# A change to a kernel

A Trainium2 kernel in raw Bass. Each change is traced through the code before it is run; then its result is given, and at the end why.

## The inputs

From the reference program:

~~~python
D_MODEL = 2048
BATCH = 1
SEQ = 256
DEPTH = 2
N_MIXERS = 2
N_S5 = (DEPTH + 1) // 2
N_DSA = DEPTH // 2
S5_GROUP = 16
S5_GROUPS = D_MODEL // S5_GROUP
S5_STATE = 64
DT_MIN = 0.001
DT_MAX = 0.1
N_HEADS = 16
HEAD_DIM = D_MODEL // N_HEADS
IDX_HEADS = 16
IDX_DIM = 64
TOPK_MAX = 256
Q_BLOCK = 128
ROPE_THETA = 10000.0
DSA_IN = 3 * D_MODEL + IDX_HEADS * IDX_DIM + IDX_HEADS + IDX_DIM
D_FF = ((8 * D_MODEL // 3 + 255) // 256) * 256
ALPHA = (2.0 * DEPTH) ** 0.25
BETA = (8.0 * DEPTH) ** -0.25
LN_EPS = 1e-5
kernel_name = "hybrid_s5_dsa_deepnorm_adaln"
_drawn_inputs = setup_inputs
def setup_inputs(seed: int = 0) -> dict:
    key = jax.random.key(seed)
    ks = jax.random.split(key, 24)
    f32 = jnp.float32
    D = D_MODEL
    def nrm(k, shape, scale):
        return jax.random.normal(k, shape, f32) * scale
    x = nrm(ks[0], (BATCH, SEQ, D), 1.0)
    c = nrm(ks[1], (BATCH, D), 1.0)
    positions = (jax.random.randint(ks[2], (BATCH, 1), 0, 4096) + jnp.arange(SEQ)[None, :]).astype(jnp.int32)
    ada_w = nrm(ks[3], (DEPTH, D, 6 * D), 0.1 * D ** -0.5)
    ada_b = nrm(ks[4], (DEPTH, 6 * D), 0.01)
    ln_g = 1.0 + nrm(ks[5], (DEPTH, 2, D), 0.02)
    ln_b = nrm(ks[6], (DEPTH, 2, D), 0.02)
    s5_in_w = nrm(ks[7], (N_S5, D, D), D ** -0.5)
    n_idx = jnp.arange(S5_STATE, dtype=f32)
    s5_a_re = -0.5 * jnp.exp(nrm(ks[8], (N_S5, S5_GROUPS, S5_STATE), 0.05))
    s5_a_im = math.pi * n_idx + nrm(ks[9], (N_S5, S5_GROUPS, S5_STATE), 0.05)
    s5_log_dt = jax.random.uniform(ks[10], (N_S5, S5_GROUPS), f32, math.log(DT_MIN), math.log(DT_MAX))
    s5_b_re = nrm(ks[11], (N_S5, S5_GROUPS, S5_STATE, S5_GROUP), (2 * S5_GROUP) ** -0.5)
    s5_b_im = nrm(ks[12], (N_S5, S5_GROUPS, S5_STATE, S5_GROUP), (2 * S5_GROUP) ** -0.5)
    s5_c_re = nrm(ks[13], (N_S5, S5_GROUPS, S5_GROUP, S5_STATE), S5_STATE ** -0.5)
    s5_c_im = nrm(ks[14], (N_S5, S5_GROUPS, S5_GROUP, S5_STATE), S5_STATE ** -0.5)
    s5_d = nrm(ks[15], (N_S5, D), 1.0)
    s5_glu_w = nrm(ks[16], (N_S5, D, 2 * D), D ** -0.5)
    s5_glu_w = s5_glu_w.at[:, :, :D].multiply(BETA)
    s5_glu_b = nrm(ks[17], (N_S5, 2 * D), 0.01)
    dsa_in_w = nrm(ks[18], (N_DSA, D, DSA_IN), D ** -0.5)
    dsa_out_w = nrm(ks[19], (N_DSA, D, D), BETA * D ** -0.5)
    ffn_w_in = nrm(ks[20], (DEPTH, D, 2 * D_FF), D ** -0.5)
    ffn_w_out = nrm(ks[21], (DEPTH, D_FF, D), BETA * D_FF ** -0.5)
    return {"x": x, "c": c, "positions": positions, "ada_w": ada_w, "ada_b": ada_b,
            "ln_g": ln_g, "ln_b": ln_b, "s5_in_w": s5_in_w, "s5_a_re": s5_a_re, "s5_a_im": s5_a_im,
            "s5_log_dt": s5_log_dt, "s5_b_re": s5_b_re, "s5_b_im": s5_b_im, "s5_c_re": s5_c_re,
            "s5_c_im": s5_c_im, "s5_d": s5_d, "s5_glu_w": s5_glu_w, "s5_glu_b": s5_glu_b,
            "dsa_in_w": dsa_in_w, "dsa_out_w": dsa_out_w, "ffn_w_in": ffn_w_in, "ffn_w_out": ffn_w_out}
def setup_inputs(seed=0):
    import zlib
    import numpy as np
    out = dict(_drawn_inputs(seed))
    spreads = {}
    factors = {'ada_b': 4.95,
     's5_a_re': 64.0,
     's5_a_im': 36.584,
     's5_log_dt': 37.856,
     's5_b_re': 48.496,
     's5_b_im': 51.208,
     's5_c_re': 49.584,
     's5_c_im': 49.576,
     's5_glu_b': 8.0}
    for name, (base, spread) in spreads.items():
        noise = np.random.default_rng([zlib.crc32(name.encode()), seed]).standard_normal(out[name].shape)
        drawn = base * np.exp(spread * noise) if base else spread * noise
        out[name] = __import__('jax').numpy.asarray(drawn.astype(out[name].dtype))
    for name, factor in factors.items():
        out[name] = (out[name] * factor).astype(out[name].dtype)
    return out
~~~

## The kernel

This version passes the check below. Parts that the changes do not touch are left out, as marked.

~~~python
from contextlib import ExitStack
import numpy as np
import concourse.bass as bass
from concourse import mybir
F32 = mybir.dt.float32
F32R = mybir.dt.float32r
I32 = mybir.dt.int32
ALU = mybir.AluOpType
ACT = mybir.ActivationFunctionType
AXX = mybir.AxisListType.X
ds = bass.ds
P = 128
SEQ = 256
TOK = SEQ // P
D = 2048
KT = D // P
# ... lines 17 to 29 left out
NB = 512
UK = 2
KEY_K = 8
KEY_W = IDX_HEADS + IDX_DIM
RING = 4
CW = 1024
HALVES = D // CW
AW = 512
AU = D // P
VUNITS = HALVES * AU
FRONT = 2 * VUNITS
# ... lines 41 to 47 stand in the diff
G = D // AW
STREAM = [(0, 0, 3 * D, None, 2 * KT), (G, 0, 5 * D, 1, None), (2 * G, 1, 2 * D, 0, None), (3 * G, 1, 0, None, 4 * KT),
          (5 * G, 1, 3 * D, None, 6 * KT), (7 * G, 1, 5 * D, 1, None)]
# ... lines 51 to 53 left out
PIECES = ((0, 0), (1, 0), (0, HALF), (1, HALF))
# ... lines 55 to 65 left out
    for at, dim in ((0, HD), (HD // 2, IDX_DIM)):
# ... lines 67 to 75 left out
def build(nc, x, c, positions, ada_w, ada_b, ln_g, ln_b, s5_in_w, s5_a_re, s5_a_im, s5_log_dt, s5_b_re, s5_b_im,
          s5_c_re, s5_c_im, s5_d, s5_glu_w, s5_glu_b, dsa_in_w, dsa_out_w, ffn_w_in, ffn_w_out, consts, out):
    ctx = ExitStack()
    with ctx:
# ... lines 80 to 93 left out
        ctx.enter_context(nc.sbuf_tensor("slab", [P, top[0] // 4], F32))
        def at(name, where, shape, dtype=F32, plus=0):
            return nc.alloc_sbuf_tensor_at(name, shape, dtype, offset=base + MAP[where] + plus)
# ... lines 97 to 107 left out
        grow = at("grow", "growA", [P, 2 * D])
        ada_raw = at("ada_raw", "ada_raw", [P, ARING, AW])
        ada_acc = at("ada_acc", "ada_acc", [P, 2, AW])
        brow = at("brow", "brow", [P, AW])
        acc_hi = at("acc_hi", "brow", [P, AW], F32R, plus=2 * K)
        diagonal = at("diagonal", "brow", [P, AW // P, P], plus=2 * K)
# ... lines 114 to 120 stand in the diff
        gate_bias = at("gate_bias", "stgB", [P, NB], plus=2 * K)
        lnrow = at("lnrow", "lnrow", [P, 2, 2, NB])
        glub = at("glub", "lnrow", [P, 2, NB])
        stg = [at("stgA", "stgA", [P, TOK, NB]), at("stgB", "stgB", [P, TOK, NB])]
# ... lines 125 to 210 left out
        PS = [ctx.enter_context(nc.psum_tensor("psA", [P, TOK, NB], F32)),
              ctx.enter_context(nc.psum_tensor("psB", [P, TOK, NB], F32))]
        T = ctx.enter_context(nc.psum_tensor("psT", [P, 2, NB], F32))
        M = ctx.enter_context(nc.psum_tensor("psM", [P, 2, NB], F32))
        keys = M[:, 0, SEQ:2 * SEQ].rearrange("p (t c) -> p t c", t=TOK)
        def sem(name):
            return ctx.enter_context(nc.semaphore(name))
        w_landed = [sem(f"w_landed{n}") for n in range(RING)]
        w_hi_ready, w_lo_ready, w_used = sem("w_hi_ready"), sem("w_lo_ready"), sem("w_used")
# ... lines 220 to 222 left out
        ada_used, brow_landed, chunk_summed, chunk_stored = (sem("ada_used"), sem("brow_landed"), sem("chunk_summed"),
                                                          sem("chunk_stored"))
        col_landed = [sem(f"col_landed{n}") for n in range(CRING)]
        rows_read, rows_turned, cols_added = sem("rows_read"), sem("rows_turned"), sem("cols_added")
        col_used, bias_landed, bias_ready = sem("col_used"), sem("bias_landed"), sem("bias_ready")
        ps_free = [sem("psA_free"), sem("psB_free")]
        T_full, T_hi, T_free = sem("T_full"), sem("T_hi"), sem("T_free")
        rope_ready, rows_landed, row_used = sem("rope_ready"), [sem("rows_landed0"), sem("rows_landed1")], sem("row_used")
        glub_landed, sigmoid_done = sem("glub_landed"), sem("sigmoid_done")
        xn_ready, scale_ready, h_hi, h_ready = sem("xn_ready"), sem("scale_ready"), sem("h_hi"), sem("h_ready")
        var_ready, std_ready = sem("var_ready"), sem("std_ready")
        gained, half_full, last_landed = sem("gained"), sem("half_full"), sem("last_landed")
        dve = sem("dve")
        const_ready, constants = sem("const_ready"), sem("constants")
        x_landed, in_landed, b_landed, cm_landed = sem("x_landed"), sem("in_landed"), sem("b_landed"), sem("cm_landed")
        pe_prep, act_prep, dve_prep = sem("pe_prep"), sem("act_prep"), sem("dve_prep")
        lam_ready, lam_turned, lam_spread, cmask_ready = sem("lam_ready"), sem("lam_turned"), sem("lam_spread"), sem("cmask_ready")
        c_turned, c_stored, bbar_ready, bbar_turned = sem("c_turned"), sem("c_stored"), sem("bbar_ready"), sem("bbar_turned")
# ... lines 241 to 246 stand in the diff
        diag_ready, x_scaled = sem("diag_ready"), sem("x_scaled")
        gbias_landed, gate_ready, gate_full, gate_done = sem("gbias_landed"), sem("gate_ready"), sem("gate_full"), sem("gate_done")
        idx_full, idx_relu, idx_read = sem("idx_full"), sem("idx_relu"), sem("idx_read")
        key_raw, key_turned = sem("key_raw"), sem("key_turned")
        lg_read = sem("lg_read")
        lg_full, lg_ready, exp_done, p_ready, pT_full, pT_ready, o_full, o_hi, o_ready = (
            sem("lg_full"), sem("lg_ready"), sem("exp_done"), sem("p_ready"), sem("pT_full"), sem("pT_ready"),
            sem("o_full"), sem("o_hi"), sem("o_ready"))
        out_ready, out_landed = sem("out_ready"), sem("out_landed")
        class Run:
            def __init__(self, kind, n, w, col, row=0, units=KT // UK, layer=0, part=0, ada=(), dense=None, before=None):
                self.kind, self.n, self.w, self.row, self.units = kind, n, w, row, units
                self.col = col
                self.step = 2 * NB if col[1] - col[0] == NB else NB
                self.layer, self.part, self.before = layer, part, before
                self.ada, self.dense = list(ada), dense
# ... lines 263 to 269 stand in the diff
        for layer in range(DEPTH):
            if layer == 1:
                runs += [Run("rope", 4, dsa_in_w[0], (0, NB), layer=1, dense=(22, 3, 4, 19), before="ln"),
                         Run("idx", 1, dsa_in_w[0], (3 * D, 3 * D + NB), layer=1, ada=[(0, 1, 25)]),
                         Run("ki", 1, dsa_in_w[0], (3 * D + IDX_HEADS * IDX_DIM, 0), units=KT // KEY_K, layer=1),
                         Run("v", 2, dsa_in_w[0], (2 * D, 2 * D + NB), layer=1, dense=(26, 1, 6, 0)),
                         Run("z", 2, dsa_out_w[0], (0, NB), layer=1, part=2, ada=[(0, 1, 27)], before="attention")]
            done = 0
            for part, n in enumerate(parts):
                ada = [[[(1, 4, 5)], [], []], [[(1, 4, 28)], [], []]][layer][part]
                dense = [[None, (10, 5, 5, 0), (17, 4, 5, 0)], [None, None, None]][layer][part]
                z_ada = [[[(0, 2, 8)], [(0, 2, 15)], []], [[(0, 1, 31)], [], []]][layer][part]
                runs += [Run("ff", n, ffn_w_in[layer], (done * NB, D_FF + done * NB), layer=layer, part=part, ada=ada,
                             dense=dense, before="ln" if part == 0 else None),
# ... lines 284 to 291 left out
        unit = turn = hs = aT_parts = norms = 0
# ... lines 293 to 311 left out
        UNITS, TURNS, NORMS = unit, turn, norms
        AHEAD = RING - 1
        def splits_last(r):
            return r is runs[-1] or runs[runs.index(r) + 1].before == "ln"
        def whole(r, i, s):
            return r is glu and i + s == 0
# ... lines 318 to 324 left out
        for r in runs:
            for i in range(r.n):
                for n in range(r.per):
# ... lines 328 to 331 left out
                    slot = min(range(2 * RING if split(r, i, n // r.units) else RING), key=lambda k: (held[k], -k))
# ... lines 333 to 348 left out
        def filled_to(r):
            return r.unit + r.n * r.per if r is s5_in or splits_last(r) else UNITS
# ... lines 351 to 362 left out
        def ada_units(r, i, n):
            if r.dense:
                return [(r.dense[0] + c, k) for c, k in ada_spread(r, i, n)]
            q = chunk_of(r, i)
            return [(q, k) for k in ada_at(n, r.per)] if q is not None else []
        def ada_ended(r, i, n, later):
            if r.dense:
                at_ = i * r.per + n - later
                return [r.dense[0] + c for c, k in ada_spread(r, 0, at_) if k == AU - 1] if at_ >= 0 else []
            q = chunk_of(r, i)
            return [q] if q is not None and n == r.per - 5 + later else []
        def col_place(a):
            if a < FRONT:
                half, n = divmod(a, VUNITS)
                return n % 2, n // 2, half
            v, n = divmod(a, VUNITS)
# ... lines 379 to 386 stand in the diff
        def col_tile(a):
            n = col_slot(a)[0]
            return col_raw[0][:, n] if n < RING else col_raw[n // 2 - 1][:, n % 2]
        def col_tenant(a):
            return max((b for b in range(a) if col_slots[b] == col_slots[a]), default=-1)
        def glu_after(n):
# ... lines 393 to 399 stand in the diff
        def heads_by(step):
            first = min(max(3 * (step - WEIGH_AT), 0), IDX_HEADS)
# ... lines 402 to 419 left out
        def closing(r, i):
            if i:
                return r, i - 1
            before = runs.index(r) - 1
# ... lines 424 to 427 left out
            last = closing(r, i)
            return last if last and n == (READ_AT if last[0] is key_run else 3) else None
# ... lines 430 to 437 stand in the diff
        block = ctx.enter_context(nc.Block())
        @block.sync
        def _(sp):
            sp.dma_start(cst[:], consts).then_inc(in_landed, 16)
            sp.dma_start(cdn[0:KT], c.rearrange("b (t p) -> (b t) p", p=P)).then_inc(in_landed, 16)
            sp.dma_start(cdn[KT:2 * KT], s5_d.rearrange("b (t p) -> (b t) p", p=P)).then_inc(in_landed, 16)
            sp.dma_start(parn[0:64], ln_g.rearrange("i j (t p) -> (i j t) p", p=P)).then_inc(in_landed, 16)
            sp.dma_start(parn[64:128], ln_b.rearrange("i j (t p) -> (i j t) p", p=P)).then_inc(in_landed, 16)
            sp.dma_start(a_re[:], s5_a_re[0]).then_inc(in_landed, 16)
            sp.dma_start(a_im[:], s5_a_im[0]).then_inc(in_landed, 16)
            sp.dma_start(ldt[:], s5_log_dt[0].rearrange("(g o) -> g o", o=1)).then_inc(in_landed, 16)
            for row, c0 in ((0, 0), (32, 3 * D)):
                for layer in range(DEPTH):
                    sp.dma_start(biasn[64 * layer + row:64 * layer + row + 32],
                                 ada_b[layer, c0:c0 + 2 * D].rearrange("(a p) -> a p", p=P)).then_inc(bias_landed, 16)
            sp.dma_start(pos_i[:], positions.rearrange("b (a p) -> p (b a)", p=P), allow_slow_non_contiguous=True).then_inc(in_landed, 16)
# ... lines 454 to 461 stand in the diff
            def col_unit(a):
                v, k, half = col_place(a)
                c0 = (D, 0, 2 * D, 4 * D, 3 * D)[v] + half * CW
                if col_tenant(a) >= 0:
# ... lines 466 to 476 stand in the diff
                                 r.w[row:row + KEY_K * P, col:col + KEY_W].rearrange("(k p) n -> p k n", p=P)
                                 ).then_inc(w_landed[slot], 16)
                    return
                row = r.row + k * UK * P
                sp.dma_start(w_raw[:, slot], r.w[row:row + UK * P, col:col + NB].rearrange("(k p) n -> p k n", p=P)
                             ).then_inc(w_landed[slot], 16)
# ... lines 483 to 486 left out
            sp.dma_start(Bnat[0][:], s5_b_re[0]).then_inc(b_landed, 16)
            sp.dma_start(Bnat[1][:], s5_b_im[0]).then_inc(b_landed, 16)
            for a in range(MIXED):
                col_unit(a)
                if a == 3:
                    for ri, src in ((0, s5_c_re), (1, s5_c_im)):
# ... lines 493 to 499 stand in the diff
                    sp.wait_ge(w_lo_ready, n - RING + 1)
# ... lines 501 to 506 stand in the diff
                        m = a - FRONT
# ... lines 508 to 517 stand in the diff
                        if whole(r, i, n // r.units):
# ... lines 519 to 532 stand in the diff
                                    sp.wait_ge(w_used, product(r, 0, 0))
                                ada_unit(q_, k)
                        if q is not None:
                            if i == 1 and n == 0 and r.before == "ln":
                                sp.wait_ge(w_used, product(r, 0, 0))
# ... lines 538 to 540 left out
            for n in range(4 * TOK):
                t, chunk = divmod(n, 4)
                sp.wait_ge(out_ready, n + 1)
                sp.dma_start(out.rearrange("b (a p) d -> p (b a) d", p=P)[:, t, chunk * NB:(chunk + 1) * NB],
                             xz[:, t, chunk * NB:(chunk + 1) * NB]).then_inc(out_landed, 16)
            sp.wait_ge(out_landed, 16 * 4 * TOK)
# ... lines 547 to 614 left out
        def _(act):
            sent = [0]
            def hi_unit(u):
                act.wait_ge(w_landed[u % RING], ((rounded(u) - 1) // RING + 1) * 16)
                if tenants[u] >= 0:
                    act.wait_ge(w_used, tenants[u] + 1)
                elif slots[u] >= RING:
                    act.wait_ge(s5_done, 8)
                if key_run.unit <= u < key_run.unit + key_run.per:
                    nc.scalar.activation(key_flat(high(u)), key_flat(w_raw[:, u % RING]), ACT.Copy).then_inc(w_hi_ready, 1)
                else:
                    nc.scalar.activation(high(u), w_raw[:, u % RING], ACT.Copy).then_inc(w_hi_ready, 1)
                sent[0] = u + 1
            def hi_to(place, most, end):
                for u in ready_at(sent[0], place, most, end):
                    hi_unit(u)
# ... lines 631 to 664 left out
            def make_h(g):
                act.wait_ge(scale_ready, g // 2 + 1)
                act.wait_ge(T_full, s5_in.hturn + g + 1)
                if g >= 2:
                    act.wait_ge(h_ready, s5_in.h0 + g - 1)
                for j in range(4):
                    k = 4 * g + j
                    ins = nc.scalar.activation(staged[g % 2][:, j], T[:].rearrange("p a (b t) -> p (a b) t", t=SEQ)[:, j],
                                               ACT.Identity, scale=scol[:, k:k + 1], bias=bcol[:, k:k + 1])
                ins.then_inc(T_free, 1)
            def h_high(g):
                act.wait_ge(T_free, s5_in.hturn + g + 1)
                nc.scalar.activation(hT_hi[:, 4 * g:4 * g + 4], staged[g % 2][:], ACT.Copy).then_inc(h_hi, 1)
# ... lines 678 to 683 left out
                stored(Btab[0], n, b_turned, b_stored)
            for n in range(8):
# ... lines 686 to 695 stand in the diff
            def half_h(r, t, g):
                if t + g == 0:
                    act.wait_ge(scale_ready, r.norm + 3)
                act.wait_ge(T_full, r.hturn + 4 * t + g + 1)
# ... lines 700 to 708 left out
                nc.scalar.activation(hT_hi[:, 4 * g:4 * g + 4, t * P:(t + 1) * P], h32, ACT.Copy).then_inc(h_hi, 1)
            def across(r):
                new = next_of(r)
                finish(r, r.n - 1, 0)
                end = r.unit + r.n * r.per
# ... lines 714 to 744 left out
            def gelu(n):
                half, tok = PIECES[n][0], slice(n // 2 * P, n // 2 * P + P)
# ... lines 747 to 784 left out
            def attention():
                A = TOK * HEADS
                for a in range(A + 3):
                    if 2 <= a < A + 2:
# ... lines 789 to 791 left out
                        nc.scalar.activation(probT[:, b % 2, 0:N], T[:, b % 2, 0:N], ACT.Copy).then_inc(pT_ready, 1)
# ... lines 793 to 799 left out
                    if a >= 6 and a % 4 == 2:
                        g = (a - 6) // 4
                        t, h = divmod(4 * g, HEADS)
                        act.wait_ge(o_full, g + 1)
# ... lines 804 to 812 stand in the diff
                    nc.scalar.activation(stg[0][:], PS[0][:], ACT.Silu).then_inc(ps_free[0], 1)
                if r.kind == "glu" and s == 0:
                    act.wait_ge(ps_free[0], r.use[0] + i + 1)
                    nc.scalar.activation(stg[0][:], stg[0][:], ACT.Sigmoid).then_inc(sigmoid_done, 1)
                if r.kind == "v":
                    nc.scalar.activation(v[:, :, cols(i, s)], PS[s][:], ACT.Copy).then_inc(ps_free[s], 1)
                if r.kind == "ki":
                    act.wait_ge(w_used, product(r, 0, 0))
                    nc.scalar.activation(kiT[0:r.width], M[0:r.width, 0, 0:SEQ], ACT.Copy).then_inc(key_raw, 1)
            def turned(r, i, s):
                if r.kind == "u":
                    if i + s == 2:
                        act.wait_ge(chunk_summed, EARLY)
                    read_T(r, i, s, uT[:, i * 8 + s * 4:i * 8 + s * 4 + 4])
                if r.kind == "rope":
                    read_T(r, i, s, qkT[:, i * 8 + s * 4:i * 8 + s * 4 + 4])
                if r.kind == "idx":
                    if s == 0:
                        act.wait_ge(row_used, 4 * (NORMS - 1))
                    read_T(r, i, s, qiT[:, 4 * s:4 * s + 4])
                if r.kind == "ff" and s == 1:
# ... lines 834 to 842 stand in the diff
                if r.before == "s5":
                    s5()
# ... lines 845 to 862 stand in the diff
                        if split(r, i, n // r.units):
                            continue
                        if n == 0 and last:
                            finish(*last, last[0].blocks - 1)
# ... lines 867 to 874 stand in the diff
                        if r.kind == "v":
                            relu_heads(i * r.per + n)
                        if r.blocks == 2 and n == r.units + 3:
                            turned(r, i, 0)
# ... lines 879 to 888 stand in the diff
            chain = [0]
            def link(ins):
# ... lines 891 to 894 left out
            def lo_unit(u):
                vec.wait_ge(w_hi_ready, rounded(u))
                if key_run.unit <= u < key_run.unit + key_run.per:
                    V.tensor_tensor(key_flat(low(u)), key_flat(w_raw[:, u % RING]), key_flat(high(u)).bitcast(F32), ALU.subtract
                                    ).then_inc(w_lo_ready, 1)
                else:
                    V.tensor_tensor(low(u), w_raw[:, u % RING], high(u).bitcast(F32), ALU.subtract).then_inc(w_lo_ready, 1)
                sent[0] = u + 1
            def lo_to(place, most, end):
                for u in ready_at(sent[0], place, most, end):
                    lo_unit(u)
            def ada_unit(q, k):
# ... lines 907 to 922 left out
            def store_chunk(q):
# ... lines 924 to 944 left out
            def front_columns(half):
                vec.wait_ge(rows_turned, half + 1)
                turned = M[:, 1].rearrange("p (b j r) -> p j b r", b=4, r=32)[:, :, :, 0]
# ... lines 948 to 1066 left out
            def h_low(g):
                vec.wait_ge(h_hi, s5_in.h0 + g + 1)
                V.tensor_tensor(hT_lo[:, 4 * g:4 * g + 4].rearrange("p a t -> p (a t)"),
                                staged[g % 2][:].rearrange("p a t -> p (a t)"),
                                hT_hi[:, 4 * g:4 * g + 4].rearrange("p a t -> p (a t)").bitcast(F32), ALU.subtract
                                ).then_inc(h_ready, 1)
            def half_lo(r, t, g):
                vec.wait_ge(h_hi, r.h0 + 4 * t + g + 1)
                tok = slice(t * P, (t + 1) * P)
# ... lines 1076 to 1111 left out
            def across(r):
                new = next_of(r)
                finish(r, r.n - 1, 0)
                end = r.unit + r.n * r.per
# ... lines 1116 to 1169 left out
            def states(slot):
                now, before = streams(slot), streams(slot - 1) if slot else []
                for j, (h, f) in enumerate(now):
# ... lines 1173 to 1176 left out
                    width = f.stop - f.start
# ... lines 1178 to 1331 left out
            def finish(r, i, s):
# ... lines 1333 to 1345 left out
                if r.kind == "glu":
                    vec.wait_ge(w_used, product(r, i, s))
                    if s == 0:
                        vec.wait_ge(glub_landed, i * 32 + 32)
                    V.tensor_tensor(stg[s][:], PS[s][:], glub[:, s].unsqueeze(1).to_broadcast([P, TOK, NB]), ALU.add
                                    ).then_inc(ps_free[s], 1)
                if r.kind == "glu" and s == 1:
                    vec.wait_ge(ps_free[1], full)
                    link(V.tensor_tensor(stg[1][:], stg[0][:], stg[1][:], ALU.mult))
                    c = slice(i * NB, (i + 1) * NB)
                    link(V.tensor_tensor(xz[:, :, c], xz[:, :, c], stg[1][:], ALU.add))
# ... lines 1357 to 1362 stand in the diff
                    V.tensor_tensor(stg[1][:], stg[0][:], PS[1][:], ALU.mult).then_inc(ps_free[1], 1)
                if r.kind in ("rope", "idx"):
                    heads, half, table = (4, 64, "h") if r.kind == "rope" else (8, 32, "i")
                    rope(r, i, s, heads, half, table).then_inc(rope_ready, 1)
            def turned(r, i, s):
                if r.kind == "ff" and s == 1:
                    vec.wait_ge(T_hi, r.aT0 + i + 1)
                    V.tensor_tensor(aT_lo[:, 4 * i:4 * i + 4].rearrange("p a t -> p (a t)"), T[:].rearrange("p a t -> p (a t)"),
                                    aT_hi[:, 4 * i:4 * i + 4].rearrange("p a t -> p (a t)").bitcast(F32), ALU.subtract
                                    ).then_inc(T_free, 1)
            for r in runs:
                if r.before == "s5":
                    s5()
                elif r.before == "attention":
# ... lines 1377 to 1394 stand in the diff
                        if split(r, i, n // r.units):
                            continue
                        if n == 0 and last:
                            finish(*last, last[0].blocks - 1)
                        if r.blocks == 2 and n == r.units:
# ... lines 1400 to 1421 left out
        def _(pe):
            MM = nc.tensor.matmul
# ... lines 1424 to 1433 left out
            def sum_chunk(q):
                if q:
                    pe.wait_ge(chunk_stored, q)
                if q in (0, EARLY):
                    pe.wait_ge(cols_added, 5 if q else 4)
                if q >= EARLY:
                    pe.wait_ge(acc_split, q - EARLY + 1)
                    MM(M[:, 1], ones[:], acc_hi[:], start=True, stop=False)
                    ins = MM(M[:, 1], ones[:], acc_lo[q % 2][:], start=False, stop=True)
                else:
                    pe.wait_ge(ada_used, (q + 1) * AU)
                    for j in range(AW // P):
                        ins = MM(M[:, 1, j:j + 1], ada_sum(q)[:, j * P:(j + 1) * P], ones[:, 0:1].bitcast(F32), start=True, stop=True)
                ins.then_inc(chunk_summed, 1)
# ... lines 1448 to 1477 left out
            def turn_x(r, g):
                turn_T(r.hturn + g + 1, [(x_landed, 16)], lambda t, j: xz[:, t, g * NB + j * P:g * NB + (j + 1) * P])
# ... lines 1480 to 1551 left out
            pe.wait_ge(scaled_ready, 1)
# ... lines 1553 to 1555 left out
            pe.wait_ge(scaled_ready, 2)
# ... lines 1557 to 1562 left out
            turn_row(0, M[:, 1], front_row[:, 0])
            pe.wait_ge(lam_spread, 1)
            turn_x(s5_in, 0)
# ... lines 1566 to 1589 stand in the diff
                    pe.wait_ge(chunk_stored, EARLY)
                if n < 2:
                    for s in range(2):
                        pe.wait_ge(ps_free[s], s5_in.n)
# ... lines 1594 to 1630 left out
            def whole_products(k, t):
                tok = slice(t * P, (t + 1) * P)
                pe.wait_ge(gelu_done, 1 + 2 * t + k // 4)
                pe.wait_ge(raw_landed[k], 16)
                for kk in range(UK):
                    kt = k * UK + kk
                    ins = MM(PS[0][:, t], uT[:, kt, tok], glu_raw[k][:, kk], start=kt == 0, stop=kt == KT - 1)
                return ins
            def s5():
                at_ = [FRONT]
                def units(n):
# ... lines 1642 to 1701 left out
            def key_products(k, u, hi, lo):
                for kk in range(KEY_K):
                    kt = k * KEY_K + kk
# ... lines 1705 to 1749 left out
            def turn(r, i, s):
                if r.kind in ("u", "rope", "idx"):
                    ready = (ps_free[s], r.use[s] + i + 1) if r.kind == "u" else (rope_ready, r.roped + i * 2 + (s + 1))
                    turn_T(r.turn + i * r.turns + (s + 1), [ready], lambda t, j: stg[s][:, t, j * P:(j + 1) * P])
                if r.kind == "ff" and s == 1:
                    turn_T(r.turn + i + 1, [(ps_free[1], r.use[1] + i + 1)], lambda t, j: stg[1][:, t, j * P:(j + 1) * P])
                if r.kind == "ki":
                    pe.wait_ge(rope_ready, r.roped + 1)
                    pe.wait_ge(T_free, r.turn)
                    for t in range(TOK):
                        ins = nc.tensor.transpose(T[:, 0, t * P:(t + 1) * P], stg[0][:, t, 0:P], ident[:])
                    ins.then_inc(T_full, 1)
            def operands(r, i, s, k, t=None):
                if r.kind == "z" and r.before is None:
                    pe.wait_ge(T_free, ff_turn + k // 2 + 1)
                    return aT_hi, aT_lo
                if r.kind == "glu":
                    pe.wait_ge(s5_done, min(8, k + 1 + 8 * i))
                    return aT_hi, aT_lo
                elif r.before == "attention":
                    pe.wait_ge(o_ready, (TOK - 1) * HEADS // 4 + k // 2 + 1)
                elif r.before == "x":
                    pe.wait_ge(h_ready, r.h0 + k // 2 + 1)
# ... lines 1773 to 1785 stand in the diff
                u, i = product(r, r.n - 1, 0), r.n - 1
                pe.wait_ge(ps_free[1], r.use[1] + i)
                for t in range(TOK):
                    for k in range(r.units):
# ... lines 1790 to 1794 left out
                        if t == 1:
                            ins.then_inc(w_used, 1)
# ... lines 1797 to 1800 left out
                pe.wait_ge(ps_free[0], new.use[0])
                for t in range(TOK):
                    for k in range(new.units):
# ... lines 1804 to 1809 left out
                        if t == 0:
                            pe.wait_ge(w_lo_ready, rounded(new.unit + k))
                        ins = products(new, 0, k, t, new.unit + k, *operands(new, 0, 0, k, t))
                        if t == 1:
# ... lines 1814 to 1825 stand in the diff
                        s, k = divmod(n, r.units)
                        if split(r, i, s) or whole(r, i, s):
                            continue
                        read = read_before(r, i, n)
                        if read:
# ... lines 1831 to 1838 stand in the diff
                            pe.wait_ge(ps_free[s], r.use[s] + i)
                        pe.wait_ge(w_lo_ready, rounded(u + n))
                        hi, lo = operands(r, i, s, k)
                        if r is key_run:
                            ins = key_products(k, u + n, hi, lo)
# ... lines 1844 to 1846 left out
                        ins.then_inc(w_used, 1)
# ... lines 1848 to 1876 left out
~~~

## The check

Each version is built for the chip and then run in the instruction-level simulator with its race detector on. The run must end, and the outputs must be finite and agree with the reference within bounds. A version can fail by a data race, a semaphore race, a deadlock, NaN or inf, wrong values, a read of memory that it has not written, or a refusal by the build. The simulator fills memory that was never written with NaN and refuses most reads of bytes that still belong to an earlier tile.

## Change 1, to the kernel above

~~~diff
--- before.py
+++ after.py
@@ -41,7 +41,7 @@
 COLS = 4 * VUNITS
 CRING = 8
 X_AT = 28
-MIXED = FRONT - AU
+MIXED = FRONT - 24
 STATE_RING = 7
 EARLY = 2
 ARING = 8
@@ -114,7 +114,8 @@
         acc_lo = [at(f"acc_lo{n}", "ada_acc", [P, AW], F32R, plus=n * 2 * K) for n in range(2)]
         col_raw = [at("col_raw0", "w_raw", [P, 4, CW]), at("col_raw1", "growA", [P, 2, CW]), at("col_raw2", "stgA", [P, 2, CW])]
         late_row = at("late_row", "stgB", [P, NB])
-        early_raw = [at("early_raw0", "growA", [P, 4, AW]), at("early_raw1", "more", [P, 4, AW])]
+        early_raw = at("early_raw", "growA", [P, 4, AW])
+        partial = at("partial", "more", [P, 2, TOK, NB])
         early_acc = at("early_acc", "uT", [P, EARLY, AW], plus=12 * K)
         Ddiag = at("Ddiag", "more", [P, KT, P])
         gate_row = at("gate_row", "stgB", [P, NB])
@@ -241,6 +242,7 @@
         bdiag_ready, b_turned, b_stored = sem("bdiag_ready"), sem("b_turned"), sem("b_stored")
         scaled_ready, scaled_turned, scaled_stored = sem("scaled_ready"), sem("scaled_turned"), sem("scaled_stored")
         pair_full, pair_masked, c_scaled = sem("pair_full"), sem("pair_masked"), sem("c_scaled")
+        part_free, part_added = [sem("part_free0"), sem("part_free1")], sem("part_added")
         bu_full, bu_read_act, bu_read_dve = sem("bu_full"), sem("bu_read_act"), sem("bu_read_dve")
         rec, y_full, gelu_done, g_hi, s5_done = (
             sem("rec"), sem("y_full"), sem("gelu_done"), sem("g_hi"), sem("s5_done"))
@@ -263,7 +265,7 @@
                 self.blocks = 1 if kind == "ki" else 2
                 self.per = self.blocks * units
                 self.width = IDX_HEADS + IDX_DIM if kind == "ki" else NB
-        s5_in = Run("u", 2, s5_in_w[0], (0, NB), dense=(0, EARLY, 4, 10), before="x")
+        s5_in = Run("u", 2, s5_in_w[0], (0, NB), dense=(0, EARLY, 4, 16), before="x")
         glu = Run("glu", 4, s5_glu_w[0], (D, 0), dense=(EARLY, 3, 13, 9), before="s5")
         runs = [s5_in, glu]
         parts = [4, 4, 3]
@@ -379,8 +381,12 @@
             k, half = divmod(n, HALVES)
             return v, k, half
         col_slots = [a % CRING if a < MIXED else CRING // 2 + a % (CRING // 2) for a in range(FRONT)]
-        beside = (4, 4, 4, 2, 2, 0, 0, 0)
-        crossed = [(k, s) for k in range(6) for s in range(2)] + [(6, 0), (7, 0), (6, 1), (7, 1)]
+        beside = (0, 2, 2, 2, 2, 2, 2, 2, 2, 2, 2, 2, 2, 0, 0, 0)
+        closing_early = [(0, 0), (0, 1), (1, 0), (1, 1), (2, 0), (3, 0), (2, 1), (3, 1)]
+        placed = [(1, k, s) for k, s in closing_early]
+        placed += [(0, k, s) for k in range(4) for s in range(2)]
+        placed += [(0, k + 4, s) for k, s in closing_early]
+        placed += [(1, k, s) for s in range(2) for k in range(4, 8)]
         col_slots += [m % STATE_RING for m in range(COLS - FRONT)]
         def col_slot(a):
             return col_slots[a], 16 * col_slots[:a + 1].count(col_slots[a])
@@ -393,7 +399,7 @@
             return max(a for a in range(COLS) if col_slots[a] == n) + 1
         def ada_tile(q, k):
             if q < EARLY:
-                return early_raw[k % ARING // 4][:, k % 4]
+                return early_raw[:, k % 4]
             return ada_raw[:, k % ARING]
         def ada_sum(q):
             return early_acc[:, q] if q < EARLY else ada_acc[:, q % 2]
@@ -430,8 +436,8 @@
         def closes(r):
             return r is runs[-1] or bool(runs[runs.index(r) + 1].before)
         def product(r, i, s):
-            if r is s5_in and i + s == 0:
-                return r.unit + crossed.index((r.units - 1, 0)) + 1
+            if r is s5_in:
+                return placed.index((i, r.units - 1, s)) + 1
             return r.unit + i * r.per + (s + 1) * r.units
         def cols(i, s):
             return slice(i * (2 * NB) + s * NB, i * (2 * NB) + s * NB + NB)
@@ -454,8 +460,9 @@
             def ada_unit(q, k):
                 chunk0, layer, c0, _, _ = streamed(q)
                 u = q * AU + k
-                if u >= ARING:
-                    sp.wait_ge(ada_used, u - ARING + 1)
+                ring = 4 if q < EARLY else ARING
+                if u >= ring:
+                    sp.wait_ge(ada_used, u - ring + 1)
                 sp.dma_start(ada_tile(q, k),
                              ada_w[layer, k * P:(k + 1) * P, c0 + (q - chunk0) * AW:c0 + (q - chunk0 + 1) * AW]
                              ).then_inc(ada_landed[k % ARING], 16)
@@ -466,11 +473,11 @@
                     sp.wait_ge(col_used, col_tenant(a) + 1)
                 sp.dma_start(col_tile(a), ada_w[0, k * P:(k + 1) * P, c0:c0 + CW]).then_inc(col_landed[col_slot(a)[0]], 16)
             def w_unit(r, i, n):
+                slot = (r.unit + i * r.per + n) % RING
                 s, k = divmod(n, r.units)
-                if r is s5_in and i == 0:
-                    k, s = crossed[n]
+                if r is s5_in:
+                    i, k, s = placed[n]
                 col = r.col[s] + i * r.step
-                slot = (r.unit + i * r.per + n) % RING
                 if r is key_run:
                     row = r.row + k * KEY_K * P
                     sp.dma_start(key_tile(w_raw[:, slot]),
@@ -493,7 +500,7 @@
                         sp.dma_start(Cnat[ri][:], src[0].rearrange("(t g) q n -> (g q) t n", g=8)).then_inc(cm_landed, 16)
                 if a == X_AT:
                     sp.dma_start(xz[:], x.rearrange("b (a p) d -> p (b a) d", p=P)).then_inc(x_landed, 16)
-            for n in range(8):
+            for n in range(len(placed)):
                 if n < RING:
                     sp.wait_ge(col_used, MIXED - CRING + n + 1)
                 else:
@@ -501,6 +508,11 @@
                 w_unit(s5_in, 0, n)
                 for a in range(MIXED + sum(beside[:max(0, n - 1)]), MIXED + sum(beside[:n])):
                     col_unit(a)
+                if n >= 2:
+                    for q_, k in ada_units(s5_in, 0, n - 2):
+                        if q_ + k == 0:
+                            sp.wait_ge(col_used, FRONT)
+                        ada_unit(q_, k)
             for r in runs:
                 if r is glu:
                     for a in range(FRONT, COLS):
@@ -508,10 +520,12 @@
                         if m < RING:
                             sp.wait_ge(w_lo_ready, glu.unit - RING + m + 1)
                         elif m == RING:
-                            sp.wait_ge(ada_used, EARLY * AU - ARING // 2)
+                            sp.wait_ge(ada_used, EARLY * AU)
+                        elif m == 6:
+                            sp.wait_ge(T_full, s5_in.turn + 3)
                         col_unit(a)
                     sp.wait_ge(bu_full, 8)
-                for i in range(r.n):
+                for i in range(r.n if r is not s5_in else 0):
                     q = chunk_of(r, i)
                     for n in range(r.per):
                         u = r.unit + i * r.per + n
@@ -519,14 +533,12 @@
                             raw_unit(n)
                         elif r is glu and i == 0 and n < r.units + RING:
                             sp.wait_ge(col_used, glu_after(n - r.units))
-                        elif u >= 8:
+                        else:
                             sp.wait_ge(w_lo_ready, rounded(u - RING))
-                        if u >= 8 and not whole(r, i, n // r.units):
+                        if not whole(r, i, n // r.units):
                             w_unit(r, i, n)
                         if r.dense and i * r.per + n >= 2:
                             for q_, k in ada_units(r, 0, i * r.per + n - 2):
-                                if q_ + k == 0:
-                                    sp.wait_ge(col_used, FRONT)
                                 if r is glu and (q_, k) == (EARLY, 0):
                                     sp.wait_ge(y_full, len(PIECES))
                                 if r.before == "ln" and (q_, k) == (r.dense[0], 0):
@@ -686,10 +698,13 @@
                 stored(Btab[1], n, scaled_turned, scaled_stored)
             read_row(0)
             make_h(0)
+            act.wait_ge(pair_full, 4)
+            act.wait_ge(scaled_ready, 2)
+            h_high(0)
+            hi_unit(0)
             make_h(1)
-            act.wait_ge(pair_full, 4)
-            h_high(0)
             h_high(1)
+            hi_unit(1)
             def std(norm, t):
                 act.wait_ge(var_ready, TOK * norm + t + 1)
                 nc.scalar.activation(rstd[:, t, 1:2], rstd[:, t, 0:1], ACT.Sqrt).then_inc(std_ready, 1)
@@ -804,9 +819,9 @@
                         nc.scalar.activation(hT_hi[:, h:h + 4, t * P:(t + 1) * P],
                                              M[:, g % 2].rearrange("p (h t) -> p h t", t=P), ACT.Copy).then_inc(o_hi, 1)
             def finish(r, i, s):
-                if r.kind in ("u", "v") or (r.kind == "ff" and s == 0):
+                if (r.kind == "u" and i == 0) or r.kind == "v" or (r.kind == "ff" and s == 0):
                     act.wait_ge(w_used, product(r, i, s))
-                if r.kind == "u":
+                if r.kind == "u" and i == 0:
                     nc.scalar.activation(stg[s][:], PS[s][:], ACT.Copy).then_inc(ps_free[s], 1)
                 if r.kind == "ff" and s == 0:
                     act.wait_ge(ps_free[1], r.use[1] + i)
@@ -834,9 +849,9 @@
                     read_T(r, i, 0, aT_hi[:, 4 * i:4 * i + 4], hi=True)
                 if r.kind == "ki" and s == 0:
                     read_T(r, i, 0, kiT[:])
-            def skip_diagonals():
-                act.wait_ge(ada_used, EARLY * AU)
-                for f in range(KT):
+            def skip_diagonals(s):
+                act.wait_ge(part_added, s + 1)
+                for f in range(8 * s, 8 * s + 8):
                     ins = nc.scalar.activation(Ddiag[:, f], ident[:], ACT.Copy, scale=dcol[:, f:f + 1])
                 ins.then_inc(diag_ready, 1)
             for r in runs:
@@ -845,18 +860,24 @@
                 elif r.before == "attention":
                     attention()
                 if r is s5_in:
-                    act.wait_ge(c_scaled, 2)
-                    hi_to(0, AHEAD, UNITS)
-                    for n in range(r.per):
-                        if n == 14:
-                            finish(r, 0, 0)
-                        hi_to(n, 2, UNITS)
-                        if n == 3:
+                    for n in range(len(placed)):
+                        if n in (6, 8):
+                            act.wait_ge(w_used, n)
+                            s = (n - 6) // 2
+                            nc.scalar.activation(partial[:, s], PS[s][:], ACT.Copy).then_inc(part_free[s], 1)
+                        if n in (product(r, 0, 0), product(r, 0, 1)):
+                            finish(r, 0, n // product(r, 0, 1))
+                        hi_to(n, 2, filled_to(r))
+                        if n == 13:
                             read_row(1)
-                        if n in (4, 6):
-                            make_h(n // 2)
-                            h_high(n // 2)
-                for i in range(r is s5_in, r.n):
+                        if n in (14, 15):
+                            make_h(n - 12)
+                            h_high(n - 12)
+                        if n in (25, 27, 31):
+                            turned(r, *((0, 0), (0, 1), (1, 0))[(n - 25) // 2 if n < 31 else 2])
+                        if n == 30:
+                            skip_diagonals(0)
+                for i in range(r.n if r is not s5_in else 0):
                     u = r.unit + i * r.per
                     last = closing(r, i)
                     for n in range(r.per):
@@ -867,8 +888,6 @@
                         if r.blocks == 2 and n == r.units:
                             finish(r, i, 0)
                         hi_to(u + n, 2, filled_to(r))
-                        if r is s5_in and n == 1:
-                            turned(r, 0, 0)
                         read = read_before(r, i, n)
                         if read:
                             turned(*read, read[0].blocks - 1)
@@ -879,10 +898,10 @@
                 if splits_last(r):
                     across(r)
                 elif closes(r):
-                    if r is s5_in:
-                        skip_diagonals()
                     finish(r, r.n - 1, r.blocks - 1)
                     turned(r, r.n - 1, r.blocks - 1)
+                    if r is s5_in:
+                        skip_diagonals(1)
         @block.vector
         def _(vec):
             V = nc.vector
@@ -1357,6 +1376,13 @@
                     for t in range(TOK):
                         ins = V.bn_stats(stats[:, t, i], xz[:, t, c])
                     link(ins)
+                if r.kind == "u" and i == 1:
+                    vec.wait_ge(w_used, product(r, i, s))
+                    vec.wait_ge(T_full, r.turn + s + 1)
+                    vec.wait_ge(part_free[s], 1)
+                    V.tensor_tensor(stg[s][:], PS[s][:], partial[:, s], ALU.add).then_inc(ps_free[s], 1)
+                    vec.wait_ge(ps_free[s], r.n)
+                    vec.sem_inc(part_added, 1)
                 if r.kind == "ff" and s == 1:
                     vec.wait_ge(ps_free[0], r.use[0] + i + 1)
                     vec.wait_ge(w_used, product(r, i, 1))
@@ -1377,18 +1403,22 @@
                     attention()
                 if r is s5_in:
                     h_low(0)
+                    vec.wait_ge(scaled_turned, 8)
+                    lo_unit(0)
                     h_low(1)
-                    vec.wait_ge(scaled_turned, 8)
-                    lo_to(0, AHEAD, UNITS)
-                    for n in range(r.per):
-                        lo_to(n, 2, UNITS)
-                        if n == 4:
+                    for n in range(len(placed)):
+                        if n == product(r, 1, 0):
+                            finish(r, 1, 0)
+                        lo_to(n, 2, filled_to(r))
+                        if n == 14:
                             front_columns(1)
-                        if n in (5, 7):
-                            h_low((n - 1) // 2)
+                        if n in (15, 16):
+                            h_low(n - 13)
                         for c, kk in ada_units(r, 0, n):
                             ada_unit(c, kk)
-                for i in range(r is s5_in, r.n):
+                        for c in ada_ended(r, 0, n, 4):
+                            store_chunk(c)
+                for i in range(r.n if r is not s5_in else 0):
                     u = r.unit + i * r.per
                     last = closing(r, i)
                     for n in range(r.per):
@@ -1566,24 +1596,34 @@
             col_units(VUNITS, VUNITS + 4)
             turn_x(s5_in, 1)
             col_units(VUNITS + 4, MIXED)
-            def crossing():
+            def projection():
+                r = s5_in
                 pe.wait_ge(pair_masked, 4)
-                for n in range(s5_in.per):
-                    k, s = crossed[n]
-                    if 0 < n < 8:
+                pe.wait_ge(scaled_stored, 8)
+                for n, (i, k, s) in enumerate(placed):
+                    if 0 < n < len(beside):
                         col_units(MIXED + sum(beside[:n - 1]), MIXED + sum(beside[:n]))
                     if n == 2:
-                        turn_x(s5_in, 2)
-                    if n == 6:
+                        turn_x(r, 2)
+                    if n == 14:
                         pe.wait_ge(cols_added, 2)
                         turn_row(1, M[:, 1], front_row[:, 1])
-                    if n == 8:
-                        turn_x(s5_in, 3)
+                    if n == 15:
+                        turn_x(r, 3)
+                    if n in (25, 27, 31):
+                        turn(r, *((0, 0), (0, 1), (1, 0))[(n - 25) // 2 if n < 31 else 2])
+                    if n in (8, 9):
+                        pe.wait_ge(part_free[s], 1)
+                    if i == 1 and k == 4:
+                        pe.wait_ge(ps_free[s], 1)
                     pe.wait_ge(w_lo_ready, n + 1)
-                    hi, lo = operands(s5_in, 0, s, k)
+                    hi, lo = operands(r, i, s, k)
+                    begin, end = (0, KT) if i == 0 else (0, KT // 2) if n < 8 else (KT // 2, KT)
                     for t in range(TOK):
-                        ins = products(s5_in, s, k, t, n, hi, lo)
+                        ins = products(r, s, k, t, n, hi, lo, begin, end)
                     ins.then_inc(w_used, 1)
+                    for c in ada_ended(r, 0, n, 2):
+                        sum_chunk(c)
             def inputs(n):
                 pe.wait_ge(T_free, s5_in.turn + min(4, n // 2 + 1 if n != 1 else 4))
                 if n == 1:
@@ -1773,13 +1813,13 @@
                 elif r.before == "ln":
                     pe.wait_ge(h_ready, r.h0 + 4 * (TOK - 1 if t is None else t) + k // 2 + 1)
                 return hT_hi, hT_lo
-            def products(r, s, k, t, u, hi, lo):
+            def products(r, s, k, t, u, hi, lo, begin=0, end=None):
                 tok = slice(t * P, (t + 1) * P)
                 for kk in range(UK):
                     kt = k * UK + kk
                     for m, (a_, b_) in enumerate(((hi, high(u)), (hi, low(u)), (lo, high(u)))):
-                        ins = MM(PS[s][:, t, 0:r.width], a_[:, kt, tok], b_[:, kk, 0:r.width], start=kt == 0 and m == 0,
-                                 stop=k == r.units - 1 and kk == UK - 1 and m == 2)
+                        ins = MM(PS[s][:, t, 0:r.width], a_[:, kt, tok], b_[:, kk, 0:r.width], start=kt == begin and m == 0,
+                                 stop=kt == (end or r.units * UK) - 1 and m == 2)
                 return ins
             def across(r):
                 new = next_of(r)
@@ -1814,12 +1854,12 @@
                             ins.then_inc(w_used, 1)
             for r in runs:
                 if r is s5_in:
-                    crossing()
+                    projection()
                 elif r.before == "s5":
                     s5()
                 elif r.before == "attention":
                     attention()
-                for i in range(r is s5_in, r.n):
+                for i in range(r.n if r is not s5_in else 0):
                     u = r.unit + i * r.per
                     last = closing(r, i)
                     for n in range(r.per):
@@ -1831,8 +1871,6 @@
                             turn(*read, read[0].blocks - 1)
                         if n == 1 and last and last[0] is key_run:
                             turn_keys()
-                        if r is s5_in and n == 1:
-                            turn(r, 0, 0)
                         if s == 1 and k == 3:
                             turn(r, i, 0)
                         if k == 0 and r.use[s] + i:
~~~

### Trace

1. The diff in order:
 - MIXED goes from FRONT-16 to FRONT-24=40.
 - `early_raw` shrinks to four slots at growA, and `partial` (8 KiB) goes to "more".
 - New semaphores are `part_free` (two) and `part_added`.
 - s5_in's last `dense` entry goes from 10 to 16.
 - `beside`, `placed` and `product` are rewritten.
 - The sync queue loads 32 placed units, uses a ring of 4 for early ada units, and has a new wait at state unit m=6.
 - Act's prologue drops `c_scaled` and gains `scaled_ready, 2`.
 - Act, DVE and PE each run one loop of 32 steps, and the second output half is summed from `partial` plus PS.
 - `skip_diagonals` splits in two. `products` gains begin/end.

2. `placed`, run by hand:
 - n=0..7 are (1,k,s) for k 0..3, closing s=0 at n=5 and s=1 at n=7.
 - n=8..15 are (0,0..3,s).
 - n=16..23 are (0,4..7,s), with (0,7,0) at 21 and (0,7,1) at 23.
 - n=24..27 are (1,4..7,0), and n=28..31 are (1,4..7,1).
 - So product gives 22, 24, 28 and 32. All 32 triples appear once.

3. Does accumulation start and stop correctly? For n<8, begin,end=0,8: start at kt=0 and stop at kt=7 (k=3, kk=1). For i=0 the range is 0..16. For n>=24, start is at kt=8 and stop at kt=15. Each `PS[s][:, t]` is its own bank, and no second group opens in it before the first is read. The starts match the Trainium skill's PSUM page, where `first_mm` clears a whole bank.

4. PS handoffs.
 - Act at n=6 waits w_used 6, copies PS[0] and increments part_free[0]; at n=8 it waits w_used 8 and copies PS[1].
 - PE n=8 and n=9 have s=0 and 1 and wait part_free[s].
 - Act n=22 and n=24 run finish(0,0) and finish(0,1), each raising ps_free to 1. PE n=24 and n=28 wait for 1.
 - DVE n=28 waits w_used 28, and its closing finish needs 32. `inputs` waits ps_free[s]>=2, which DVE provides. No reader is passed.

5. stg reuse. DVE overwrites stg[s] only after `T_full, r.turn + s + 1`. PE's turns (0,0) and (0,1) stand at n=25 and 27, giving exactly those counts. PE's turn (1,0) at n=31 needs ps_free[0]>=2, from DVE n=28, and T_free turn+2, from Act n=27. The order closes without a cycle.

6. `partial` and Ddiag share "more". Each is 8 KiB: partial[:,0] is the first 4 KiB, Ddiag 0..7, and partial[:,1] is Ddiag 8..15. `part_added` rises after DVE waits its own ps_free[s]>=2, so the read of `partial` has finished. Act at n=30 waits 1 and after closing waits 2. Overwriting is ordered.

7. Does `diag_ready` rising twice break its reader? The reader's wait is in left-out lines and was satisfied by one increment. It may pass after only Ddiag 0..7. However, Act issues the second half before its s5 work, and ScalarE is strict FIFO by the Trainium skill's PSUM page. The printed lines do not show whether PE also waits on a later Act result before y. A residual risk stays here.

8. Column units. PE at n=2 consumes 40,41 and at n=13 consumes 62,63. Sync issues the same pairs at the same n. Unit 44 at n=4 waits for tenant 40, consumed at PE n=2 after product 1, whose weight landed earlier. Weight n=0 waits col_used 33, that is unit 32 in slot 0; n=3 waits 36. No hang and no overlap with w_raw.

9. growA. early_raw equals the 8 KiB of col_raw1; sync waits `col_used, FRONT` before ada (0,0). Ring 4: u=4 waits ada_used 1, u=31 waits 28, and u=32 returns to ring 8. State unit m=4 waits ada_used 32, covering all four slots. m=6 lands at stgA and waits T_full turn+3, the transpose of stg[0] for (1,0). Slot 6 is 4 KiB, exactly stg[0].

10. Step placement of ada units depends on `ada_spread`, left out. The other tuples are consistent with (first, count, tail, lead). That gives 32 units over steps 16..27: sums of the last chunk near PE n=29, store near DVE n=31. `ada_unit` at sync step n-2 only needs ada_used from earlier steps, while weight n is already issued.

11. Middle trips for deadlock.
 - PE n=13 ends the columns; Act n=13 reads row 1; PE n=14 turns it; DVE n=14 runs front_columns(1).
 - Act n=14 make_h(2) needs that and turn_x 2, from PE n=2.
 - PE n=15 turn_x 3 needs T_free from make_h(2). Act n=15 make_h(3) follows.
 - DVE n=15 and 16 run h_low(2) and h_low(3). PE n=16 (k=4) needs h_ready 3 and n=20 (k=6) needs 4.
 - At Act n=15, hi unit 18 needs w_used 15, and PE product 14 depends on nothing later. Acyclic.

12. uT and early_acc. early_acc is the last 4 KiB of uT, indices 12..15. Of the `turned` calls only turned(1,1) writes them, and it has i+s==2 and waits chunk_summed 2. The moved turned(1,0) writes 8..11, outside that range.

13. Prologue. `pair_full, 4` now precedes make_h(1). PE's lines 1563 to 1566 run turn_row, turn_x(0) and col_units with no pair product between, so the pairs come earlier and no cycle forms. hi_unit(0) needs w_raw slot 0, hence col_used 33, issued before turn_x(1). The removed `c_scaled, 2` may have guarded the high weight slots; MAP and its producer are left out. PE now waits `scaled_stored, 8`, and DVE keeps `scaled_turned, 8` before lo_unit(0).

14. Weighing. Accumulation ranges, handoffs, shared bytes and trip order close. What stays open is the dropped c_scaled wait, the earlier write to "more" at n=6, and diag_ready's first count. The riskiest new access is `partial` under Ddiag, closed by `act.wait_ge(part_added, s + 1)`. The forecast is a pass, with a data race as the main alternative.

Verdict before the run: it passes the check (chance of passing: 69 in 100).

### Result

The version passed the check.

## Why change 1 passed

A near version failed with a data race:

~~~text
RaceCondition: Single-core race (core 0)
WRITE(col_raw2_70) without proper synchronization with prior op READ(stgA_80) which is PE instruction #730, but this WRITE is only synchronized with PE instructions through #689. The current op is SDMA packets on HWDGE queue of SP (qSPDynamicHW) engines 0,1,2,3,4,5,6,7,8,9,10,11,12,13,14,15 (#152 on engine 0).
Prior Instruction I-13713 :  PE Matmult wait:S[T_free]>=6 out=[dt.float32@psT_set:[[1024, 128], [1, 128]]] in=[dt.float32@ident_82_set:[[128, 128], [1, 128]], dt.float32@stgA_80_set:[[1024, 128], [1, 128]]] start_tensor_calc=True stop_tensor_calc=True is_transpose=True tile_size=(128, 128) tile_position=(0, 0) 
[cut]
~~~

From that version to this one:

~~~diff
--- before.py
+++ after.py
@@ -522,4 +522,6 @@
                         elif m == RING:
                             sp.wait_ge(ada_used, EARLY * AU)
+                        elif m == 6:
+                            sp.wait_ge(T_full, s5_in.turn + 3)
                         col_unit(a)
                     sp.wait_ge(bu_full, 8)
~~~

State unit m=6 uses slot 6, `col_raw[2][:, 0]`: 4 KiB at stgA, the same bytes as `stg[0]`. The change moves PE's transpose of `stg[0]` for (1,0) to n=31. DVE only fills that tile at its n=28, after w_used 28.

The waits on m=0..3 (`w_lo_ready`) show that weights were split, and m=4's `ada_used, EARLY * AU` shows that ada units were consumed. Neither follows PE's transpose.

The near version lacked only `sp.wait_ge(T_full, s5_in.turn + 3)`. Its message names exactly this pair: a write of col_raw2 on SP's queue against a PE transpose reading stgA, #730, with the write ordered only through #689. T_full turn+3 is reached when turns (0,0), (0,1) and (1,0) are done, so the wait covers the last read of `stg[0]`. The message's T_free>=6 fits the third turn, with turn = 4.

In the old kernel this turn stood at s=1, k=3 of the second half, product 27 counting from 0. Likely the `w_lo_ready` waits already covered it there.

The rule, that a DMA must be ordered after the last reader, comes from the message.

The trace in hindsight. The forecast was right. Step 9 decided it: it tied m=6 to stgA, found slot 6 to be exactly `stg[0]`, and named the T_full turn+3 wait. Step 14 ranked `partial` under Ddiag as riskiest instead; the near version's run shows the stgA load was an access that really breaks. 

The pass settles, for the simulator, the doubts on the dropped `c_scaled` wait, the write to "more" at n=6 and the first count of `diag_ready`; some of their producers and readers are in left-out lines. Step 7 left its reader open, step 10 rested on the unprinted `ada_spread`, and step 11's "hi unit 18" on the unprinted `ready_at` and tenants. None of this was run on a chip.

To carry over. When a transpose or other last read of a staging tile moves later in an engine's loop, check each DMA that reuses those bytes for a wait that covers that read, since waits on weight splits or on other units' consumption need not cover it.
